# A change to a kernel

A Trainium2 kernel in raw Bass. Each change is traced through the code before it is run; then its result is given, and at the end why.

## The inputs

From the reference program:

~~~python
D_MODEL = 1024
BATCH = 1
SEQ = 1024
DEPTH = 1
DEC_BATCH = 8
DEC_SEQ = 4
PAST_LEN = 8192
PAGE_SIZE = 128
BRANCH_WIDTH = D_MODEL // 2
N_BRANCHES = 3
CONV_A_WIDTH = 31
CONV_A_GROUPS = 8
SGU_CHUNK = 128
SGU_HEADS = 8
CONV_C_WIDTH = 3
N_GROUPS = 4
EXPERTS_PER_GROUP = 8
N_EXPERTS = N_GROUPS * EXPERTS_PER_GROUP
TOP_K = 2
D_FF_EXPERT = D_MODEL // 2
MOE_BLOCK = 128
IN_COLS = 7 * BRANCH_WIDTH + N_BRANCHES * D_MODEL
EPS = 1e-6
kernel_name = "hybrid_conv_sgu_shortconv_hmoe_step"
_drawn_inputs = setup_inputs
def setup_inputs(seed: int = 0) -> dict:
    key = jax.random.key(seed)
    k = jax.random.split(key, 30)
    L, D, W, E, F = DEPTH, D_MODEL, BRANCH_WIDTH, N_EXPERTS, D_FF_EXPERT
    f32 = jnp.float32
    def nrm(i, shape, s):
        return jax.random.normal(k[i], shape, f32) * s
    return {
        "x_prompt": nrm(0, (BATCH, SEQ, D), 1.0),
        "x_sample": nrm(1, (DEC_BATCH, DEC_SEQ, D), 1.0),
        "c_prompt": nrm(2, (BATCH, D), 1.0),
        "c_sample": nrm(3, (DEC_BATCH, D), 1.0),
        "state_conv_a": nrm(4, (L, DEC_BATCH, CONV_A_WIDTH - 1, W), 0.5),
        "state_conv_c": nrm(5, (L, DEC_BATCH, CONV_C_WIDTH - 1, W), 1.0),
        "norm1_g": 1.0 + nrm(6, (L, D), 0.02),
        "norm2_g": 1.0 + nrm(7, (L, D), 0.02),
        "w_ada": nrm(8, (L, D, 6 * D), 0.3 * D ** -0.5),
        "b_ada": nrm(9, (L, 6 * D), 0.02),
        "w_in": nrm(10, (L, D, IN_COLS), D ** -0.5),
        "a_dw_w": nrm(11, (L, CONV_A_WIDTH, W), CONV_A_WIDTH ** -0.5),
        "a_dw_b": nrm(12, (L, W), 0.02),
        "a_norm_g": 1.0 + nrm(13, (L, W), 0.02),
        "a_norm_b": nrm(14, (L, W), 0.02),
        "b_norm_g": 1.0 + nrm(15, (L, W), 0.02),
        "b_norm_b": nrm(16, (L, W), 0.02),
        "b_spatial_w": nrm(17, (L, SGU_HEADS, SGU_CHUNK, SGU_CHUNK), SGU_CHUNK ** -0.5),
        "b_spatial_b": 1.0 + nrm(18, (L, SGU_HEADS, SGU_CHUNK), 0.02),
        "c_conv_w": nrm(19, (L, CONV_C_WIDTH, W), CONV_C_WIDTH ** -0.5),
        "w_branch": nrm(20, (L, N_BRANCHES, W, D), W ** -0.5),
        "w_out": nrm(21, (L, D, D), D ** -0.5),
        "w_router_g": nrm(22, (L, D, N_GROUPS), D ** -0.5),
        "b_router_g": nrm(23, (L, N_GROUPS), 0.01),
        "w_router_e": nrm(24, (L, D, E), D ** -0.5),
        "b_router_e": nrm(25, (L, E), 0.01),
        "w1": nrm(26, (L, E, D, F), D ** -0.5),
        "w3": nrm(27, (L, E, D, F), D ** -0.5),
        "w2": nrm(28, (L, E, F, D), F ** -0.5),
        "final_norm_g": 1.0 + nrm(29, (D,), 0.02),
    }
def setup_inputs(seed=0):
    import zlib
    import numpy as np
    out = dict(_drawn_inputs(seed))
    spreads = {}
    factors = {'norm2_g': 6.913,
     'a_dw_b': 8.0,
     'a_norm_g': 8.0,
     'a_norm_b': 8.0,
     'b_norm_g': 2.907,
     'b_norm_b': 2.8,
     'b_spatial_b': 8.0,
     'b_router_g': 8.0,
     'b_router_e': 8.0,
     'final_norm_g': 2.92}
    for name, (base, spread) in spreads.items():
        noise = np.random.default_rng([zlib.crc32(name.encode()), seed]).standard_normal(out[name].shape)
        drawn = base * np.exp(spread * noise) if base else spread * noise
        out[name] = __import__('jax').numpy.asarray(drawn.astype(out[name].dtype))
    for name, factor in factors.items():
        out[name] = (out[name] * factor).astype(out[name].dtype)
    return out
~~~

## The kernel

This version passes the check below. Parts that the changes do not touch are left out, as marked.

~~~python
import numpy as np
import concourse.bass as bass
from concourse import mybir
from contextlib import ExitStack
F32 = mybir.dt.float32
F32R = mybir.dt.float32r
BF16 = mybir.dt.bfloat16
I32 = mybir.dt.int32
U32 = mybir.dt.uint32
ALU = mybir.AluOpType
ACT = mybir.ActivationFunctionType
AX = mybir.AxisListType
P = 128
D = 1024
KD = D // P
W = D // 2
CW = W // P
SEQ, NS, TS = 1024, 8, 4
SMP = NS * TS
HALF = SEQ // 2
PT = HALF // P
TOK = SEQ + SMP
NT = 2 * PT + 1
KA, KC = 31, 3
HA, HC = KA - 1, KC - 1
HEADS = 8
# ... lines 27 to 46 left out
AS, CS = HA + TS, HC + TS
NPAR = KA + KC + 3 + NS * HC
PAR_B, PAR_G, PAR_S, PAR_H = KA + KC, KA + KC + 1, KA + KC + 2, KA + KC + 3
N_PAR = 25
N_RT = 14
N_CONST = 17
COL = dict(a_val=0, a_gt=W, b_u=2 * W, b_v=3 * W, c_b=4 * W, c_c=5 * W, c_h=6 * W, gates=7 * W)
def build(nc, x_prompt, x_sample, c_prompt, c_sample, state_conv_a, state_conv_c, norm1_g, norm2_g,
# ... lines 55 to 59 left out
    with ctx:
        def sem(name):
            return ctx.enter_context(nc.semaphore(name))
        mod_dram = nc.dram_tensor("mod_rows", (9, 6 * D), F32, kind="Internal").ap()
# ... lines 64 to 112 left out
        a_in = sb("a_in", [P, CW, HA + HALF + NS * AS])
# ... lines 114 to 124 left out
        a_tail = sb("a_tail", [P, CW, HA + SMP])
# ... lines 126 to 128 left out
        wsT = sb("wsT", [P, HEADS, P])
        wsS = sb("wsS", [SMP, HEADS, SMP])
# ... lines 131 to 133 left out
        parT = sb("parT", [P, CW, NPAR])
# ... lines 135 to 166 left out
        modr, o = at("modr", [9, 2, 512], F32, o)
        assert o <= act1_end
        csig, o = at("csig", [9, D], F32, ures_at)
        parr, o = at("parr", [NPAR, W], F32, o)
        n1r, o = at("n1r", [KD, P], F32, o)
        hist, o = at("hist", [HA * TS, 2, W], F32, o)
        wsr, o = at("wsr", [P, HEADS, P], F32, o)
# ... lines 174 to 238 left out
        par_in, c_in = sem("par_in"), sem("c_in")
# ... lines 240 to 243 left out
        consts = sem("consts")
        csig_ok, sic_ok = sem("csig_ok"), sem("sic_ok")
        modr_ok = sem("modr_ok")
        modt_ok = sem("modt_ok")
        mod_out = [sem(f"mod_out{s}") for s in range(2)]
        aux_ok = sem("aux_ok")
        bd_in = sem("bd_in")
        q_ready = [sem(f"q_ready{s}") for s in range(2)]
# ... lines 252 to 260 left out
        bb_ok, bhi_ok, blo_ok = sem("bb_ok"), sem("bhi_ok"), sem("blo_ok")
        cnv_ok, cnvp_ok = sem("cnv_ok"), sem("cnvp_ok")
        asq_ok, rs_ok, ay_ok, af_ok, ahi_ok, alo_ok = (
            sem(n) for n in ("asq_ok", "rs_ok", "ay_ok", "af_ok", "ahi_ok", "alo_ok"))
        macc_ok = sem("macc_ok")
        ot_ok = sem("ot_ok")
        xres_in = sem("xres_in")
        x1_sq = sem("x1_sq")
        h2_last = [sem(f"h2_last{s}") for s in range(2)]
        ab_in, abs_in = sem("ab_in"), sem("abs_in")
        h2_ok, h2_out, x1_out = sem("h2_ok"), sem("h2_out"), sem("x1_out")
        st_out = sem("st_out")
        block = ctx.enter_context(nc.Block())
        H2 = TM // 2
        def zv(s, g):
            return z[s][:, 0, 0:HALF] if g == 0 else z[s][:, :, 0:H2]
        def tv(ap, g):
            return ap[:, 0:HALF] if g == 0 else ap[:, 0:TM].rearrange("p (b t) -> p b t", b=2)
        def chunk(t, i):
            return t[:, i, :] if isinstance(i, int) else \
                t[:, bass.ds(i, 1), :].rearrange("p o t -> p (o t)")
        def zparts(s, g):
            return [(z[s][:, 0, 0:HALF], 0, HALF)] if g == 0 else \
                [(z[s][:, 0, 0:H2], 0, H2), (z[s][:, 1, 0:HALF - H2], H2, HALF)]
        def zsample(s):
            return z[s][:, 1, HALF - H2:H2]
        def halves(g):
            return [(0, 0, HALF)] if g == 0 else [(0, 0, H2), (1, H2, TM)]
        def seqs(ap):
            return ap.rearrange("p (n t) -> p n t", n=NS)
        def item_no(g, u, s):
            return NI * g + 2 * u + s
        def split_no(g, u, s):
            return NSPLIT * g + 2 * u + s
        def slot_use(g, u):
            return NI // 2 * g + u
        def first(u):
            return u if isinstance(u, int) else u.min_val
        QFILL, QUSE, qn, qf = {}, {}, [0, 0], [0, 0]
        def use(s, *name):
# ... lines 301 to 313 stand in the diff
            if g:
                for i in range(PT):
                    use(0, "h2T", 0, i), use(1, "lg", 0, i)
            else:
                use_ada(range(4, 12))
            for i in range(CW):
                use(0, "vT", g, i)
            for t in range(PT + g):
                use(t % 2, "sp", g, t)
            if g:
                use(0, "stA"), use(1, "stC")
            for c in range(CW):
                use(c % 2, "mu", g, c)
            use(1, "var", g)
            for c in range(CW):
                use(c % 2, "bc", g, c)
            if g == 0:
                for t in range(PT):
                    use(t % 2, "xT", 1, t)
            use(0, "oT", g, 0), use(1, "oT", g, 1)
            if g == 0:
                use(0, "xT", 1, PT)
            for n in range(2, KD):
                use(n % 2, "oT", g, n)
        for i in range(PT + 1):
            use(0, "h2T", 1, i), use(1, "lg", 1, i)
        use(0, "rank"), use(1, "cnt"), use(0, "tb"), use(1, "pos"), use(1, "list")
        def q_wait_free(pe, *name, more=0):
            s, n = QUSE[name]
            if n:
                pe.wait_ge(q_free[s], n + more)
            return s
        def q_wait_ready(eng, *name, more=0):
            s, n = QFILL[name]
            eng.wait_ge(q_ready[s], n + 1 + more)
            return s
        def q_wait_read(eng, *name, more=0):
            s, n = QUSE[name]
            eng.wait_ge(q_free[s], n + 1 + more)
        def before_wait(eng, n):
# ... lines 354 to 555 left out
        def moe_tensor(pe):
            s = q_wait_free(pe, "rank")
# ... lines 558 to 564 left out
            last.then_inc(q_ready[s], 1)
            s = q_wait_free(pe, "cnt")
            for t in range(NT):
                last = pe.matmul(q[s][0:NE, 0, 0:1], ohs[:, t, :], oneb[:, 0:1], start=(t == 0), stop=(t == NT - 1))
            last.then_inc(q_ready[s], 1)
            s = q_wait_free(pe, "tb")
# ... lines 571 to 576 left out
            last.then_inc(q_ready[s], 1)
            s = q_wait_free(pe, "pos")
            pe.wait_ge(row_ok, 1)
            pe.matmul(q[s][0:NE, 0, 0:1], trif[:], rowc[:], start=True, stop=True).then_inc(q_ready[s], 1)
            s = q_wait_free(pe, "list")
            pe.wait_ge(xls_ok, 1)
            pe.matmul(q[s][0:1, 0, 0:MAXX + 1], onef[:, 0:1], xls[:], start=True, stop=True).then_inc(q_ready[s], 1)
# ... lines 584 to 625 left out
        def moe_scalar(act):
# ... lines 627 to 646 left out
            act.dma_start(g2b[:, 0, :], mod_dram[0:1, 5 * D:6 * D].to_broadcast([P, D])).then_inc(f_par, 16)
            for n_ in range(NS):
                act.dma_start(g2b[n_ * TS:(n_ + 1) * TS, 1, :],
                              mod_dram[1 + n_:2 + n_, 5 * D:6 * D].to_broadcast([TS, D])).then_inc(f_par, 16)
# ... lines 651 to 863 left out
        def _(sp):
# ... lines 865 to 874 left out
            def load_ada(j):
                s = j % 2
                if j >= 2:
                    q_wait_ready(sp, "ada", j - 2)
                sp.dma_start(ada[:, s, :, :], ada_v[:, :, j * 512:(j + 1) * 512]).then_inc(ada_in[s], 16)
                if j >= 2:
                    sp.wait_ge(modr_ok, j - 1)
                sp.dma_start(badar[:, s, :], b_ada[0:1, j * 512:(j + 1) * 512].to_broadcast([9, 512])
                             ).then_inc(bada_in[s], 16)
            for j in range(4):
                load_ada(j)
            for g in range(2):
                load(g, 0, 0, cols_of("a_gt", 0))
                load(g, 0, 1, cols_of("a_val", 0))
                with sp.Fori(1, CW) as i:
                    load(g, i, 0, cols_of("a_gt", i))
                    load(g, i, 1, cols_of("a_val", i))
                for n in range(3 * CW):
                    if g == 0 and n == 2:
                        for j in range(4, 12):
                            load_ada(j)
                    load(g, (C0 + n) // 2, n % 2, cols_of(("c_h", "c_c", "c_b")[n % 3], n // 3))
                with sp.Fori(0, CW) as i:
                    load(g, i + B0 // 2, 0, cols_of("b_v", i))
                    load(g, i + B0 // 2, 1, cols_of("b_u", i))
                for b, n0 in ((NB_C, GC0), (NB_B, GB0), (NB_A, GA0)):
                    with sp.Fori(0, KD) as i:
                        load(g, i + n0 // 2, 0, cols_of("gates", i + b * KD))
                        load(g, i + n0 // 2, 1, w_br_v[:, b, :, bass.ds(i * P, P)], CW)
                load(g, O0 // 2, 0, w_out_v[:, :, 0:P])
                load(g, O0 // 2, 1, w_out_v[:, :, P:2 * P])
                with sp.Fori(1, KD // 2) as i:
                    for s in range(2):
                        load(g, i + O0 // 2, s, w_out_v[:, :, bass.ds(i * (2 * P) + s * P, P)])
            moe_sync(sp)
        @block.gpsimd
        def _(pool):
            def x_load(g, t):
                s, rows = x_slot(g, t), dict(tiles(g))[t]
                if XUSE[g, t]:
# ... lines 915 to 922 stand in the diff
            pool.drain()
            pool.memset(blk2[:], 0.0).then_inc(consts, 1)
            pool.drain()
            pool.wait_ge(consts, 3)
            pool.affine_select(out=ident[:], in_=ident[:], compare_op=ALU.not_equal, fill=1.0, base=0,
                               pattern=[[-1, P]], channel_multiplier=1).then_inc(consts, 1)
            pool.drain()
            for h in range(2):
                pool.memset(blk64[64 * h:64 * h + 64, 64 * h:64 * h + 64], 1.0 / 64).then_inc(consts, 1)
                pool.drain()
                pool.memset(blk2[64 * h:64 * h + 64, h:h + 1], 1.0 / 64).then_inc(consts, 1)
                pool.drain()
            pool.memset(a_in[:, :, 0:HA], 0.0).then_inc(consts, 1)
            pool.drain()
            pool.memset(p_in[:, 0:HC], 0.0).then_inc(consts, 1)
            pool.drain()
            pool.memset(wsS[:], 0.0).then_inc(consts, 1)
            pool.drain()
# ... lines 941 to 946 stand in the diff
            pool.drain()
            pool.memset(tinit[:], OOB).then_inc(rt_const, 1)
            pool.drain()
            pool.memset(tri[:], 1.0).then_inc(rt_const, 1)
            pool.drain()
            pool.memset(oneb[:], 1.0).then_inc(rt_const, 1)
            pool.drain()
            pool.memset(trif[:], 1.0).then_inc(rt_const, 1)
            pool.drain()
            pool.memset(onef[:], 1.0).then_inc(rt_const, 1)
            pool.drain()
            pool.wait_ge(rt_const, 5)
            pool.dma_start(table.rearrange("(p n) o -> p (n o)", p=P), tinit[:]).then_inc(tab_out, 16)
            for m, n in ((tri, P), (trif, NE)):
                pool.affine_select(out=m[:], in_=m[:], compare_op=ALU.is_gt, fill=0.0, base=0,
                                   pattern=[[1, n]], channel_multiplier=-1).then_inc(rt_const, 1)
                pool.drain()
            pool.iota(io32[:], pattern=[[1, NE]], base=0, channel_multiplier=0,
                      allow_small_or_imprecise_dtypes=True).then_inc(rt_const, 1)
            pool.drain()
            pool.iota(io16[:], pattern=[[1, MAXX]], base=0, channel_multiplier=0,
                      allow_small_or_imprecise_dtypes=True).then_inc(rt_const, 1)
            pool.drain()
            pool.iota(thr[:], pattern=[[P, NBLK - 1]], base=P, channel_multiplier=0,
                      allow_small_or_imprecise_dtypes=True).then_inc(rt_const, 1)
            pool.drain()
            pool.iota(bval[:], pattern=[[NE, NBLK - 1]], base=NE, channel_multiplier=1,
                      allow_small_or_imprecise_dtypes=True).then_inc(rt_const, 1)
            pool.drain()
            pool.iota(io128[:], pattern=[[1, P]], base=0, channel_multiplier=0,
                      allow_small_or_imprecise_dtypes=True).then_inc(rt_const, 1)
            pool.drain()
            pool.iota(valf[:], pattern=[[TPAD, 2], [P, NT]], base=-OOB, channel_multiplier=1,
                      allow_small_or_imprecise_dtypes=True).then_inc(rt_const, 1)
# ... lines 981 to 989 stand in the diff
                    for n in range(NS):
                        pool.dma_start(wsS[n * TS:(n + 1) * TS, :, n * TS:(n + 1) * TS],
                                       wsT[0:TS, :, 0:TS]).then_inc(bd_in, 16)
            def tail_out(g, t, rows, s=0):
                r0 = t * P + g * PT * P
                pool.dma_start(x1_dram[bass.ds(r0, rows), :], chunk(xres, t)[0:rows, :]).then_inc(x1_out, 16)
                n_ = before_wait(pool, PT * g + t + 1)
                pool.wait_ge(h2_ok, n_)
                pool.dma_start(h2_dram[bass.ds(r0, rows), :], h2s[s][0:rows, :]
                               ).then_inc(h2_last[s] if g else h2_out, 16)
            def conv_taps(g):
                q_wait_read(pool, "par")
                q_wait_read(pool, "hist")
                pool.wait_ge(z_free[1], slot_use(g, CW - 1) + 1)
                pool.wait_ge(x_sq, (PT, 2 * PT + 1)[g])
                if g:
                    pool.wait_ge(alo_ok, CW)
                pool.wait_ge(hlo_ok, (PT, 2 * PT + 1)[g])
                samples = a_in[:, 2:4, HA + HALF:].rearrange("p c (n t) -> p c n t", t=AS)
                def product(k):
                    for c in range(2):
                        wt, bias = parT[:, 2 + c, k:k + 1], parT[:, 2 + c, PAR_B:PAR_B + 1]
                        parts = [(a_in[:, 2 + c, k:k + HALF], conv[:, 2 + c, 0:HALF] if k == 0 else
                                  xs[:, k % 2, c * HALF:(c + 1) * HALF])]
                        if g:
                            parts.append((samples[:, c, :, k:k + TS], seqs(conv[:, 2 + c, HALF:TM]) if k == 0 else
                                          seqs(tap_s[:, k % 2, c, :])))
                        for x, out in parts:
                            if k == 0:
                                pool.tensor_scalar(out, x, wt, bias, ALU.mult, ALU.add)
                            else:
                                pool.tensor_scalar(out, x, wt, None, ALU.mult)
                product(0)
                product(1)
                for k in range(1, KA):
                    pool.drain()
                    if k + 1 < KA:
                        product(k + 1)
                    if g:
# ... lines 1029 to 1034 left out
            for g in range(2):
                conv_taps(g)
                if g == 1:
                    pool.wait_ge(vn_ok, 2 * PT + 1)
                    pool.dma_start(new_v_sample[0].rearrange("n t c -> (n t) c"), v_tok[0:SMP, PT, :]).then_inc(v_out, 16)
                    pool.dma_start(new_a_sample[0, :, 0:HA - TS, :], state_conv_a[0, :, TS:HA, :]).then_inc(st_out, 16)
                    q_wait_read(pool, "stA")
                    q_wait_read(pool, "stC")
                    pool.dma_start(new_a_prompt[0, 0], xs[0:HA, 0, 0:W]).then_inc(st_out, 16)
                    pool.dma_start(new_c_prompt[0, 0], xs[0:HC, 1, 0:W]).then_inc(st_out, 16)
                    for n in range(NS):
                        pool.dma_start(new_a_sample[0, n, HA - TS:HA, :], xs[n * TS:(n + 1) * TS, 0, W:D]).then_inc(st_out, 16)
                        pool.dma_start(new_c_sample[0, n], xs[n * TS + TS - HC:(n + 1) * TS, 1, W:D]).then_inc(st_out, 16)
# ... lines 1048 to 1051 left out
                if g == 0:
                    for t, _ in tiles(1):
                        x_load(1, t)
                    for s in range(2):
                        pool.wait_ge(mod_out[s], 16 * 6)
                pool.wait_ge(item_mm, item_no(g, GA0 // 2, 0))
                pool.dma_start(B2[:], mod_dram[0:1, 3 * D:4 * D].to_broadcast([P, D])).then_inc(ab_in, 16)
                pool.dma_start(A2[:], mod_dram[0:1, 4 * D:5 * D].to_broadcast([P, D])).then_inc(ab_in, 16)
                if g:
                    pool.wait_ge(alo_ok, 2 * CW)
                    for k, off in enumerate((3, 4)):
                        for n in range(NS):
                            pool.dma_start(xs_s[n * TS:(n + 1) * TS, k * D:(k + 1) * D],
                                           mod_dram[1 + n:2 + n, off * D:(off + 1) * D].to_broadcast([TS, D])
                                           ).then_inc(abs_in, 16)
                q_wait_read(pool, "oT", g, KD - 1)
                if g == 0:
                    with pool.Fori(0, PT) as t:
                        tail_out(0, t, P)
            for t, rows in tiles(1):
                tail_out(1, t, rows, t % 2)
            moe_gpsimd(pool)
        @block.scalar
        def _(act):
            act.dma_start(crow[0:1, :], c_prompt).then_inc(c_in, 16)
            act.dma_start(crow[1:9, :], c_sample).then_inc(c_in, 16)
            def par(dst, src):
                act.dma_start(dst, src).then_inc(par_in, 16)
            par(parr[0:KA, :], a_dw_w[0])
            par(parr[KA:PAR_B, :], c_conv_w[0])
            for r, v in ((PAR_B, a_dw_b), (PAR_G, a_norm_g), (PAR_S, a_norm_b)):
                par(parr[r:r + 1, :], v)
            par(parr[PAR_H:NPAR, :], state_conv_c[0].rearrange("n h c -> (n h) c"))
            par(n1r[:], norm1_g[0].rearrange("(k p) -> k p", p=P))
            for a in range(2):
                par(hist[:, a, :], state_conv_a[0, a * TS:(a + 1) * TS].rearrange("n h c -> (n h) c"))
            par(wsr[:], b_spatial_w[0].rearrange("h t s -> t h s"))
            for h in range(HEADS):
                par(s_bias[64 * (h % 2):64 * (h % 2) + 64, h // 2, :], b_spatial_b[0, h:h + 1, :].to_broadcast([64, P]))
            par(bn_g[:], b_norm_g.to_broadcast([P, W]))
            par(bn_b[:], b_norm_b.to_broadcast([P, W]))
            par(n2_b[:], norm2_g.to_broadcast([P, D]))
            par(rb[:, 0:NG], b_router_g.to_broadcast([P, NG]))
            par(rb[:, NG:NR], b_router_e.to_broadcast([P, NE]))
            par(rw[:, :, 0:NG], w_router_g[0].rearrange("(k p) c -> p k c", p=P))
            par(rw[:, :, NG:NR], w_router_e[0].rearrange("(k p) c -> p k c", p=P))
            act.wait_ge(c_in, 32)
            act.activation(csig[:], crow[:], ACT.Sigmoid).then_inc(csig_ok, 1)
            def x_square(g, t):
# ... lines 1101 to 1107 stand in the diff
                               accum_out=ssq[0:rows, n:n + 1]).then_inc(x_sq, 1)
            def h_round(g, t):
                rows = dict(tiles(g))[t]
                q_wait_read(act, "xT", g, t)
                if g and t == 0:
                    act.wait_ge(item_mm, item_no(0, O0 // 2, 0))
                act.activation(h_hi[:, :, t * P:t * P + rows], h_wide(g, t)[:, :, 0:rows], ACT.Copy).then_inc(hhi_ok, 1)
            def w_round(g, u, s, kn=KD):
                act.wait_ge(w_in_sem[s], slot_use(g, u) * 16 + 16)
                if g or first(u):
                    act.wait_ge(item_mm, item_no(g, u, s) - 1)
                act.activation(w_hi[s][:, 0:kn, :], w_raw[s][:, 0:kn, :], ACT.Copy).then_inc(whi_ok, 1)
            for t in range(PT):
                x_square(0, t)
            s = q_wait_ready(act, "par")
            act.activation(parT[:], q[s][:, 0, 0:CW * 64].rearrange("p (c n) -> p c n", n=64)[:, :, 0:NPAR],
                           ACT.Copy).then_inc(q_free[s], 1)
            s = q_wait_ready(act, "n1")
            act.activation(n1T[:], q[s][:, 0, 0:KD], ACT.Copy).then_inc(q_free[s], 1)
            s = q_wait_ready(act, "hist")
            for c in range(CW):
                last = act.activation(
                    a_in[:, c, HA + HALF:].rearrange("p (n t) -> p n t", t=AS)[:, :, 0:HA],
                    q[s][:, c // 2, (c % 2) * 240:(c % 2) * 240 + 240].rearrange("p (n h) -> p n h", h=HA), ACT.Copy)
            last.then_inc(q_free[s], 1)
            s = q_wait_ready(act, "ws")
            act.activation(wsT[:], q[s][:, :, :].rearrange("p b (h t) -> p (b h) t", t=P), ACT.Copy).then_inc(q_free[s], 1)
            q_wait_read(act, "par")
            q_wait_read(act, "ws")
            act.activation(p_hist[:], parT[:, :, PAR_H:NPAR], ACT.Copy).then_inc(aux_ok, 1)
            w_round(0, 0, 0)
            w_round(0, 0, 1)
            for t in range(PT):
                h_round(0, t)
            def tail_squares(g):
                q_wait_read(act, "oT", g, KD - 1)
                if g:
                    q_wait_read(act, "lg", 0, PT - 1)
                for t, rows in tiles(g):
                    if t:
# ... lines 1148 to 1154 left out
            for g in range(2):
# ... lines 1156 to 1220 left out
                if g == 0:
                    for s in range(2):
                        act.wait_ge(mod_out[s], 16 * 6)
# ... lines 1224 to 1229 left out
                if g:
                    act.wait_ge(cnvp_ok, 2)
                    for k, rows in ((0, HA), (1, HC)):
# ... lines 1233 to 1304 left out
        def _(dve):
# ... lines 1306 to 1324 left out
            def x_norm(g, t):
                n, rows = XN[g, t], dict(tiles(g))[t]
                dve.wait_ge(x_sq, n + 1)
                v, y, tm = (a[0:rows, n:n + 1] for a in (nv, ny, nt_))
                dve.tensor_scalar(v, ssq[0:rows, n:n + 1], 1.0 / D, EPS, ALU.mult, ALU.add)
                rsqrt(y, v, tm)
                dve.drain()
                x = x_stage(g, t)[0:rows, :]
                dve.tensor_scalar(x, x, y, None, ALU.mult).then_inc(x_n, 1)
            def x_mod(g, t):
                h = h_wide(g, t)
                s = q_wait_ready(dve, "xT", g, t)
                ps = q[s][:, :, :].rearrange("p b (k t) -> p (b k) t", t=P)
                if t < PT:
                    for k in range(KD):
                        last = dve.tensor_scalar(h[:, k, :], ps[:, k, :], modT[:, KD + k, 0:1], modT[:, k, 0:1],
                                                 ALU.mult, ALU.add)
                else:
                    for k in range(KD):
                        dve.tensor_tensor(seqs(h[:, k, 0:SMP]), seqs(ps[:, k, 0:SMP]),
                                          modT[:, KD + k, 1:9].unsqueeze(2).to_broadcast([P, NS, TS]), ALU.mult)
                    dve.drain()
                    for k in range(KD):
                        last = dve.tensor_tensor(seqs(h[:, k, 0:SMP]), seqs(h[:, k, 0:SMP]),
                                                 modT[:, k, 1:9].unsqueeze(2).to_broadcast([P, NS, TS]), ALU.add)
                last.then_inc(q_free[s], 1)
            def x_low(g, t):
                rows = dict(tiles(g))[t]
                dve.wait_ge(hhi_ok, XN[g, t] + 1)
                if g and t == 0:
                    dve.wait_ge(item_mm, item_no(0, O0 // 2, 0))
                tt(h_lo[:, :, t * P:t * P + rows], h_wide(g, t)[:, :, 0:rows],
                   h_hi[:, :, t * P:t * P + rows].bitcast(F32), ALU.subtract).then_inc(hlo_ok, 1)
            dve.wait_ge(csig_ok, 1)
            tt(crow[:], crow[:], csig[:], ALU.mult).then_inc(sic_ok, 1)
            s = q_wait_ready(dve, "sic")
            dve.tensor_copy(sicT[:], q[s][:, 0, 0:KD * 9].rearrange("p (k n) -> p k n", n=9)).then_inc(q_free[s], 1)
            def ada_piece(j):
                dve.wait_ge(bada_in[j % 2], 16 * (j // 2 + 1))
                if j >= 2:
                    dve.wait_ge(mod_out[j % 2], 16 * (j // 2))
                    if j - 2 < 6:
                        q_wait_ready(dve, "modT", j - 2)
                s = q_wait_ready(dve, "ada", j)
                tt(modr[:, j % 2, :], q[s][0:9, 0, :], badar[:, j % 2, :], ALU.add).then_inc(modr_ok, 1)
                if j < 6:
# ... lines 1371 to 1380 stand in the diff
                dve.tensor_scalar(modT[:, KD + k, :], modT[:, KD + k, :], 1.0, n1T[:, k:k + 1], ALU.add, ALU.mult)
            dve.drain()
            w_low(0, 0, 0)
            w_low(0, 0, 1)
            x_mod(0, 0)
            for t in range(PT):
                if t + 1 < PT:
                    x_mod(0, t + 1)
                x_low(0, t)
            def smp_in(ap, seq, h):
                return ap.rearrange("p (n t) -> p n t", t=seq)[:, :, h:seq]
            def conv_taps(g, c, k, first_tap=False):
                src = chunk(a_in, c)
                wt = parT[:, c, k:k + 1] if isinstance(k, int) else parT[:, c, bass.ds(k, 1)]
                parts = [(conv[:, c, 0:HALF], src[:, bass.ds(k, HALF)])]
                if g:
                    parts.append((seqs(conv[:, c, HALF:TM]),
                                  src[:, HA + HALF:].rearrange("p (n t) -> p n t", t=AS)[:, :, bass.ds(k, TS)]))
                dve.drain()
                for out, x in parts:
                    if first_tap:
                        last = dve.tensor_scalar(out, x, wt, parT[:, c, PAR_B:PAR_B + 1], ALU.mult, ALU.add)
                    else:
                        last = dve.scalar_tensor_tensor(out, x, wt, out, ALU.mult, ALU.add)
                return last
            def tail_h2(g, t, rows=P, factors=None):
                scale, shift = factors or (A2, B2)
                if g == 0:
                    if first(t):
                        dve.wait_ge(h2_out, t * 16)
                        q_wait_ready(dve, "h2T", g, 0, more=t - 1)
                elif t < 2:
                    dve.wait_ge(h2_out, PT * 16)
                    q_wait_ready(dve, "h2T", 0, PT - 1)
                else:
                    dve.wait_ge(h2_last[t % 2], t // 2 * 16)
                    q_wait_ready(dve, "h2T", 1, t - 2)
                h = h2s[t % 2 if g else 0][0:rows, :]
                y = r2y[0:rows, t:t + 1] if isinstance(t, int) else r2y[0:rows, bass.ds(t, 1)]
# ... lines 1420 to 1435 left out
            for g in range(2):
                T = TG[g]
                def a_chunk(i):
# ... lines 1439 to 1443 left out
                    if g:
                        tt(smp_in(dst[:, HA + HALF:], AS, HA), seqs(zsample(s)), seqs(sig[:, HALF:TM]), ALU.mult)
                    for src, t0, t1 in zparts(s, g):
                        last = tt(dst[:, HA + t0:HA + t1], src, sig[:, t0:t1], ALU.mult)
# ... lines 1448 to 1451 left out
                    dve.tensor_copy(tail[:, 0:HA], dst[:, HALF:HALF + HA])
                    if g:
                        dve.tensor_copy(seqs(tail[:, HA:]), smp_in(dst[:, HA + HALF:], AS, HA))
                if g == 0:
                    dve.wait_ge(consts, N_CONST)
                    q_wait_read(dve, "hist")
# ... lines 1458 to 1461 left out
                    for j in range(4, 12):
                        ada_piece(j)
                else:
                    dve.tensor_copy(a_in[:, :, 0:HA], a_tail[:, :, 0:HA])
# ... lines 1466 to 1473 left out
                def c_chunk(i, u, s0, taps):
# ... lines 1475 to 1495 left out
                    for k in range(KC):
# ... lines 1497 to 1500 left out
                        if g:
                            parts.append((seqs(cv[:, HALF:TM]),
                                          p_in[:, HC + HALF:].rearrange("p (n t) -> p n t", t=CS)[:, :, k:k + TS]))
# ... lines 1504 to 1592 left out
                def spatial(t, rows=P):
# ... lines 1594 to 1600 left out
                    else:
                        for c in range(CW):
                            last = tt(seqs(tmp[:, c, :]), seqs(src[:, c, :]),
                                      s_bias[:, c:c + 1, 0:TS].to_broadcast([P, NS, TS]), ALU.add)
# ... lines 1605 to 1674 left out
                if g == 0:
                    x_norm(1, 0)
                    x_norm(1, 1)
                gated(NB_A, GA0, KD - 1, None)
                def out_smp(j, s):
# ... lines 1680 to 1684 left out
                    tt(seqs(ot[s][:, HALF:TM]), seqs(zsample(s)), g1.unsqueeze(2).to_broadcast([P, NS, TS]),
# ... lines 1686 to 1697 left out
                if g == 0:
# ... lines 1699 to 1702 left out
                    x_norm(1, 2)
                    x_norm(1, 3)
                    x_mod(1, 2)
                    x_mod(1, 3)
                    x_low(1, 2)
                    x_low(1, 3)
                    x_norm(1, 4)
                out_smp(0, 0)
                out_smp(0, 1)
                dve.wait_ge(xres_in, 16 * (PT + g * (PT + 1)))
                out_add(0, 0)
                out_smp(1, 0)
                out_add(0, 1)
                out_smp(1, 1)
                if g == 0:
                    x_mod(1, 4)
                    x_low(1, 4)
                with dve.Fori(2, KD // 2) as j:
                    out_add(j - 1, 0)
                    out_smp(j, 0)
                    out_add(j - 1, 1)
                    out_smp(j, 1)
                out_add(KD // 2 - 1, 0)
                out_add(KD // 2 - 1, 1)
                if g == 0:
                    w_low(1, 0, 0)
                    w_low(1, 0, 1)
            tail_start(1)
            for t in range(PT):
                tail_h2(1, t)
                if t:
                    tail_logits(1, t - 1)
            dve.wait_ge(abs_in, 16 * 2 * NS)
            scale = xs_s[:, D:2 * D]
            dve.scalar_tensor_tensor(scale, scale, 1.0, n2_b[0:SMP, :], ALU.add, ALU.mult)
            dve.drain()
            tail_h2(1, PT, SMP, (scale, xs_s[:, 0:D]))
            tail_logits(1, PT - 1)
            tail_logits(1, PT, SMP)
            moe_vector(dve)
        @block.tensor
        def _(pe):
# ... lines 1745 to 1766 stand in the diff
                last = transposed(q[s][:, 0, 9 * k:9 * k + 9], crow[:, k * P:(k + 1) * P])
            last.then_inc(q_ready[s], 1)
            q_wait_read(pe, "sic")
            def ada_piece(j):
                if j:
                    pe.wait_ge(modr_ok, j)
                pe.wait_ge(ada_in[j % 2], 16 * (j // 2 + 1))
                for k in range(KD):
                    last = pe.matmul(q[0][0:9, 0, :], sicT[:, k, :], ada[:, j % 2, k, :], start=(k == 0), stop=(k == KD - 1))
                last.then_inc(q_ready[0], 1)
                if j < 6:
                    s = q_wait_free(pe, "modT", j)
                    pe.wait_ge(modr_ok, j + 1)
                    for c in range(4):
                        last = transposed(q[s][:, 0, 9 * c:9 * c + 9], modr[:, j % 2, c * P:(c + 1) * P])
# ... lines 1782 to 1787 stand in the diff
                for k in range(KD):
                    last = transposed(q[s][:, k // 4, (k % 4) * P:(k % 4) * P + rows], x_stage(g, t)[0:rows, k * P:(k + 1) * P])
                last.then_inc(q_ready[s], 1)
            pe.wait_ge(modr_ok, 4)
            for t in range(PT):
                x_transpose(0, t)
            def item(g, u, s, hi, lo, kn=KD):
                pe.wait_ge(wlo_ok, split_no(g, u, s) + 1)
                if g or first(u):
                    pe.wait_ge(z_free[s], slot_use(g, u))
                for b, t0, t1 in halves(g):
                    for k in range(kn):
                        out = z[s][:, b, 0:t1 - t0]
                        pe.matmul(out, w_hi[s][:, k, :], hi[:, k, t0:t1], start=(k == 0), stop=False)
                        pe.matmul(out, w_hi[s][:, k, :], lo[:, k, t0:t1], start=False, stop=False)
                        last = pe.matmul(out, w_lo[s][:, k, :], hi[:, k, t0:t1], start=False, stop=(k == kn - 1))
                last.then_inc(item_mm, 1)
            def h2_transpose(g, t, rows=P):
                s, n0 = QUSE["h2T", g, 0]
                pe.wait_ge(q_free[s], n0 + t)
                pe.wait_ge(h2_ok, t + (PT * g + 1))
                for k in range(KD):
                    last = transposed(q[s][:, k // 4, (k % 4) * P:(k % 4) * P + rows],
                                      h2s[t % 2 if g else 0][0:rows, k * P:(k + 1) * P])
                last.then_inc(q_ready[s], 1)
            def logits(g, t, rows=P):
                q_wait_read(pe, "h2T", g, 0, more=t)
                s, n0 = QUSE["lg", g, 0]
                pe.wait_ge(q_free[s], n0 + t)
                for k in range(KD):
                    last = pe.matmul(q[s][0:rows, 0, 0:NR], h2T[:, k, 0:rows], rw[:, k, :], start=(k == 0), stop=(k == KD - 1))
                last.then_inc(q_ready[s], 1)
            for g in range(2):
                T = TG[g]
                pe.wait_ge(hlo_ok, PT + g * (PT + 1))
                item(g, 0, 0, h_hi, h_lo)
                if g:
                    h2_transpose(0, 0)
                item(g, 0, 1, h_hi, h_lo)
# ... lines 1827 to 1835 left out
                if g == 0:
                    for j in range(4, 12):
                        if j == 4:
                            q_wait_free(pe, "ada", 4)
                        ada_piece(j)
                    pe.wait_ge(modr_ok, 12)
# ... lines 1842 to 1844 left out
                def v_chunk(i):
# ... lines 1846 to 1852 left out
                    last.then_inc(q_ready[s], 1)
# ... lines 1854 to 1865 left out
                def spatial(t, rows=P):
                    s = q_wait_free(pe, "sp", g, t)
# ... lines 1868 to 1870 left out
                    for h in range(HEADS):
                        ws = wsT[:, h, :] if t < PT else wsS[:, h, :]
                        last = pe.matmul(q[s][64 * (h % 2):64 * (h % 2) + 64, 0, (h // 2) * rows:(h // 2 + 1) * rows],
                                         v_tok[0:rows, t, 64 * h:64 * h + 64], ws, start=True, stop=True)
                    last.then_inc(q_ready[s], 1)
# ... lines 1876 to 1882 left out
                if g:
                    for name, src, n in (("stA", a_tail, HA), ("stC", p_tail, HC)):
                        s = q_wait_free(pe, name)
# ... lines 1886 to 1888 left out
                        last.then_inc(q_ready[s], 1)
                def mean(c):
                    s = q_wait_free(pe, "mu", g, c)
# ... lines 1892 to 1895 left out
                    last.then_inc(q_ready[s], 1)
                def variance(cs):
                    s = q_wait_free(pe, "var", g)
# ... lines 1899 to 1903 left out
                    last.then_inc(q_ready[s], 1)
                def spread(c):
                    s = q_wait_free(pe, "bc", g, c)
# ... lines 1907 to 1912 left out
                    last.then_inc(q_ready[s], 1)
# ... lines 1914 to 1938 left out
                def out_transpose(j, s):
                    if isinstance(j, int):
                        q_wait_free(pe, "oT", g, 2 * j + s)
# ... lines 1942 to 1946 left out
                    last.then_inc(q_ready[s], 1)
# ... lines 1948 to 1977 left out
_OUTS = [(1, SEQ, D), (NS, TS, D), (1, 1, HA, W), (1, 1, HC, W), (1, NS, HA, W), (1, NS, HC, W), (1, NS, TS, W)]
# ... lines 1979 to 1992 left out
~~~

## The check

Each version is built for the chip and then run in the instruction-level simulator with its race detector on. The run must end, and the outputs must be finite and agree with the reference within bounds. A version can fail by a data race, a semaphore race, a deadlock, NaN or inf, wrong values, a read of memory that it has not written, or a refusal by the build. The simulator fills memory that was never written with NaN and refuses most reads of bytes that still belong to an earlier tile.

## Change 1, to the kernel above

~~~diff
--- before.py
+++ after.py
@@ -301,13 +301,14 @@
             QFILL[name], QUSE[name] = (s, qn[s]), (s, qf[s])
             qn[s] += 1
             qf[s] += name[0] != "ada"
-        use(0, "par"), use(1, "n1"), use(0, "hist"), use(1, "ws"), use(0, "sic")
+        use(0, "sic")
         def use_ada(js):
             for j in js:
                 use(0, "ada", j)
                 if j < 6:
                     use(1, "modT", j)
         use_ada(range(4))
+        use(0, "par"), use(1, "n1"), use(0, "hist"), use(1, "ws")
         for t in range(PT):
             use(t % 2, "xT", 0, t)
         for g in range(2):
@@ -915,8 +916,6 @@
                     gl, tl, _ = [k for k in XT if x_slot(*k[:2]) == s][XUSE[g, t] - 1]
                     pool.wait_ge(hlo_ok, XN[gl, tl] + 1)
                 pool.dma_start(x_stage(g, t)[0:rows, :], x_rows(g, t)).then_inc(x_in[s], 16)
-            for t in range(PT):
-                x_load(0, t)
             pool.memset(ident[:], 0.0).then_inc(consts, 1)
             pool.drain()
             pool.memset(blk64[:], 0.0).then_inc(consts, 1)
@@ -941,6 +940,13 @@
             for t_ in (rs_v, ssq, ssq2, mv, logit):
                 pool.memset(t_[:], 1.0).then_inc(consts, 1)
                 pool.drain()
+            for t in range(PT):
+                x_load(0, t)
+            def mod_store(j):
+                pool.wait_ge(modr_ok, j + 1)
+                pool.dma_start(mod_dram[:, j * 512:(j + 1) * 512], modr[:, j % 2, :]).then_inc(mod_out[j % 2], 16)
+            mod_store(0)
+            mod_store(1)
             pool.wait_ge(par_in, 16 * N_PAR)
             pool.affine_select(out=wsr[:], in_=wsr[:], compare_op=ALU.is_ge, fill=0.0, base=0,
                                pattern=[[0, HEADS], [-1, P]], channel_multiplier=1).then_inc(consts, 1)
@@ -981,9 +987,8 @@
             pool.drain()
             pool.iota(vali[:], pattern=[[TPAD, 2], [P, NT]], base=0, channel_multiplier=1).then_inc(rt_const, 1)
             pool.drain()
-            for j in range(12):
-                pool.wait_ge(modr_ok, j + 1)
-                pool.dma_start(mod_dram[:, j * 512:(j + 1) * 512], modr[:, j % 2, :]).then_inc(mod_out[j % 2], 16)
+            for j in range(2, 12):
+                mod_store(j)
                 if j == 3:
                     pool.wait_ge(aux_ok, 1)
                     pool.wait_ge(consts, N_CONST)
@@ -1101,7 +1106,7 @@
                 n, rows = XN[g, t], dict(tiles(g))[t]
                 act.wait_ge(x_in[x_slot(g, t)], 16 * (XUSE[g, t] + 1))
                 if n == 0:
-                    act.wait_ge(consts, N_CONST)
+                    act.wait_ge(consts, N_CONST - 1)
                 if n:
                     act.wait_ge(x_sq, n)
                 act.activation(x_dump(g)[0:rows, :], x_stage(g, t)[0:rows, :], ACT.Square,
@@ -1371,10 +1376,14 @@
                     s = q_wait_ready(dve, "modT", j)
                     dve.tensor_copy(modT[:, 4 * j:4 * j + 4, :], q[s][:, 0, 0:36].rearrange("p (k n) -> p k n", n=9)
                                     ).then_inc(q_free[s], 1)
-            for t in range(PT):
-                x_norm(0, t)
-            for j in range(4):
-                ada_piece(j)
+            ada_piece(0)
+            x_norm(0, 0)
+            x_norm(0, 1)
+            ada_piece(1)
+            x_norm(0, 2)
+            x_norm(0, 3)
+            ada_piece(2)
+            ada_piece(3)
             q_wait_read(dve, "n1")
             dve.drain()
             for k in range(KD):
@@ -1745,22 +1754,7 @@
             def transposed(out, src):
                 n = src.shape[0]
                 return pe.transpose(out, src, ident[0:n, 0:n])
-            pe.wait_ge(par_in, 16 * N_PAR)
-            pe.wait_ge(consts, N_CONST)
-            for c in range(CW):
-                last = transposed(q[0][:, 0, c * 64:c * 64 + NPAR], parr[:, c * P:(c + 1) * P])
-            last.then_inc(q_ready[0], 1)
-            transposed(q[1][:, 0, 0:KD], n1r[:]).then_inc(q_ready[1], 1)
-            s = q_wait_free(pe, "hist")
-            for c in range(CW):
-                for a in range(2):
-                    o = (c % 2) * 240 + a * HA * TS
-                    last = transposed(q[s][:, c // 2, o:o + HA * TS], hist[:, a, c * P:(c + 1) * P])
-            last.then_inc(q_ready[s], 1)
-            s = q_wait_free(pe, "ws")
-            for h in range(HEADS):
-                last = transposed(q[s][:, h // 4, (h % 4) * P:(h % 4 + 1) * P], wsr[:, h, :])
-            last.then_inc(q_ready[s], 1)
+            pe.wait_ge(consts, N_CONST - 1)
             s = q_wait_free(pe, "sic")
             pe.wait_ge(sic_ok, 1)
             for k in range(KD):
@@ -1782,6 +1776,25 @@
                     last.then_inc(q_ready[s], 1)
             for j in range(4):
                 ada_piece(j)
+            pe.wait_ge(par_in, 16 * N_PAR)
+            pe.wait_ge(consts, N_CONST)
+            s = q_wait_free(pe, "par")
+            pe.wait_ge(modr_ok, 4)
+            for c in range(CW):
+                last = transposed(q[s][:, 0, c * 64:c * 64 + NPAR], parr[:, c * P:(c + 1) * P])
+            last.then_inc(q_ready[s], 1)
+            s = q_wait_free(pe, "n1")
+            transposed(q[s][:, 0, 0:KD], n1r[:]).then_inc(q_ready[s], 1)
+            s = q_wait_free(pe, "hist")
+            for c in range(CW):
+                for a in range(2):
+                    o = (c % 2) * 240 + a * HA * TS
+                    last = transposed(q[s][:, c // 2, o:o + HA * TS], hist[:, a, c * P:(c + 1) * P])
+            last.then_inc(q_ready[s], 1)
+            s = q_wait_free(pe, "ws")
+            for h in range(HEADS):
+                last = transposed(q[s][:, h // 4, (h % 4) * P:(h % 4 + 1) * P], wsr[:, h, :])
+            last.then_inc(q_ready[s], 1)
             def x_transpose(g, t):
                 s, rows = q_wait_free(pe, "xT", g, t), dict(tiles(g))[t]
                 pe.wait_ge(x_n, XN[g, t] + 1)
~~~

### Trace

1. Hunks in the diff's order.
 - Slot table: "sic" becomes the first use of `q[0]`. "par", "n1", "hist", "ws" move behind `use_ada(range(4))`.
 - Pool: the four `x_load(0, t)` go from before the memsets to after them, followed by `mod_store(0)` and `mod_store(1)`, ahead of the `par_in` wait. The later loop becomes `range(2, 12)`.
 - Scalar: `x_square` waits for `consts` 16 instead of 17.
 - Vector: `x_norm(0, 0..3)` is interleaved with `ada_piece(0..3)`.
 - Tensor: it waits for `consts` 16, then runs sic and four ada pieces. The `par_in` and `consts` 17 waits and the par, n1, hist and ws transposes follow.

2. Does `consts` 16 mean what the waiters need? Increments by Pool: three memsets (3), ident's select (4), the two-trip loop (8), `a_in` (9), `p_in` (10), `wsS` (11), five memsets (16), `wsr`'s select (17). So 16 covers `ident` and `ssq`, and lacks only `wsr`. Sic reads `ident` and `crow`; `x_square` writes `ssq`, whose memset is among the 16. A `pool.drain()` stands between the increments, and only Pool makes them, so 16 names one point. `wsr` is read by the ws transposes, behind `pe.wait_ge(consts, N_CONST)`. Closed.

3. Slot numbers, run by hand.
 - sic: fill (0,0), use (0,0).
 - ada 0..3: fill (0,1) to (0,4), use (0,1), since ada does not advance `qf`.
 - modT 0..3: (1,0) to (1,3) for both.
 - par: fill (0,5), use (0,1). n1: (1,4), (1,4). hist: fill (0,6), use (0,2). ws: (1,5), (1,5).
 - Totals: `qn` = 7 and 6, `qf` = 3 and 6. The old order gave par, hist, sic plus four ada = 7 and 3, and n1, ws plus four modT = 6 and 6. Every later name keeps its number.

4. Do the increments arrive in that order? On TensorE: sic makes `q_ready[0]` 1, ada 0..3 make it 2 to 5, par 6, hist 7. On `q_ready[1]`: modT 1 to 4, n1 5, ws 6. Vector waits for ada 0 at 2 and ada 3 at 5; Scalar waits for par at 6, n1 at 5, hist at 7, ws at 6. SP's `q_wait_ready(sp, "ada", j - 2)` for j=2 is `q_ready[0]` >= 2, ada 0 itself. All agree.

5. Can a PSUM slot be overwritten before it is read? Ada does not increment `q_free`, so par's wait `q_free[0]` >= 1 says only that sic was read. The added `pe.wait_ge(modr_ok, 4)` orders par behind Vector's read of ada 3. n1 waits for `q_free[1]` >= 4, four modT copies. hist waits for `q_free[0]` >= 2, Scalar's par copy. ws waits for 5, n1's copy. Ada j waits for `modr_ok` >= j, so `q[0]` was read. Ada 0 follows `q_wait_read(pe, "sic")`. xT 0 waits for `q_free[0]` >= 3 and xT 1 for `q_free[1]` >= 6, hist and ws read. Bank sharing between engines is therefore always separated.

6. Could different increments meet one `q_free` wait? `q_free[0]` is raised by Vector (sic), then Scalar (par, hist). Par's increment needs par's fill, which followed the wait for 1. On `q_free[1]` Scalar's n1 needs a fill that followed the wait for 4. The incrementers are chained, so no substitution is possible.

7. Does Pool now block something it must serve? It issues four `x_load` first. Might one wait on `hlo_ok`? In the old position such a wait would have stood before every `consts` increment, on which `x_low` depends, and the passing version could not have ended; so the `XUSE` of tiles 0 to 3 is 0. Then `mod_store(0)` needs `modr_ok` 1: ada 0, sic, `csig_ok`, `c_in`, `consts` 16, all available, none needing Pool further. `mod_store(1)` needs `modr_ok` 2; before ada 1 Vector runs `x_norm(0, 0)` and `(0, 1)`, which need `x_sq` 1 and 2, hence `x_in` and `consts` 16, already served.

8. Vector, j=2: `mod_out[0]` >= 16 comes from `mod_store(0)`, before Pool's `par_in` wait. j=3: `mod_out[1]` >= 16 from `mod_store(1)`. `modr_ok` 4 is reached without par. Then par, n1, hist, ws, `aux_ok`. Pool's stop at j == 3 for `aux_ok` follows `mod_store(2)` and `mod_store(3)`. Ada 4 needs `mod_out[0]` >= 32, from store 2. Vector's `q_wait_read(dve, "n1")` needs `q_free[1]` >= 5; Scalar reaches n1 after four squares and par, neither of which needs Vector beyond ada 3. No cycle.

9. `modr` reuse: piece 2 overwrites slot 0 after `mod_out[0]` >= 16 and `q_wait_ready(dve, "modT", 0)`, so both readers are done. Store 2 is issued only after `modr_ok` 3, later than store 0's full 16, so two DMAs do not share that semaphore in flight; the DMA page of the Trainium skill warns of that case. `modT` is rescaled after `dve.drain()` as before.

10. Did a lost wait guard a buffer? Scalar's squares may now overlap the `par_in` DMAs. Their destinations are still live after 17 in the old order, when squares ran beside the par transposes, so `x_dump(0)` could not share them. Old squares did all finish before `ada_piece(0)` wrote `modr` and `modT`; now squares can overlap those. Whether `x_dump(0)` shares bytes with `modr` stands in left-out lines. `x_stage` was live while `modr` was written in the old order too, up to `x_transpose`, so those are separate.

11. Later reads of `parr`, `hist`, `wsr`: does anything overwrite them sooner now? The first printed large writer afterwards is `x_mod(0, 0)`, behind xT's fill. The PSUM page of the Trainium skill says matmuls complete in program order, and ws precedes xT on TensorE. Closed. `load_ada(2)` now runs earlier, but writes `ada` slot 0, which was already in use from the start.

12. `x_norm` between ada pieces uses column `n` of `nv`, `ny`, `nt_` and drains inside; ada's operands are unrelated. No new operand form appears, nor any space growth.

13. Weighing: the counts, slots and wait chains all close. The riskiest new access is the par transpose into `q[0]` straight after ada 3, closed by `pe.wait_ge(modr_ok, 4)`. The remaining doubt is the unseen place of `x_dump(0)` against `modr`, which would be a data race. The forecast is a pass.

Verdict before the run: it passes the check (chance of passing: 86 in 100).

### Result

The version passed the check.

## Why change 1 passed

A near version deadlocked:

~~~text
DeadlockException: Deadlock detected!
simulate(): machine quiescent with 16 timeline(s) still parked — deadlock:
  Core 0: DVE waits for ACT, ACT waits for PL, PL waits for DVE.
  The program has branches, so an instruction said to be still to come may never run.
  Core 0: DVE is stuck at I-2904 (TensorScalarPtr, kernel.py:1334): x_sq (Sem130) is 0 and must be >= 1. ACT I-1738 (Activation, kernel.py:1112) would add 1, but ACT is stuck at it; 8 more instructions would add to it.
[cut]
~~~

From that version to this one:

~~~diff
--- before.py
+++ after.py
@@ -1107,5 +1107,5 @@
                 act.wait_ge(x_in[x_slot(g, t)], 16 * (XUSE[g, t] + 1))
                 if n == 0:
-                    act.wait_ge(consts, N_CONST)
+                    act.wait_ge(consts, N_CONST - 1)
                 if n:
                     act.wait_ge(x_sq, n)
~~~

The place most easily broken is the ring that the early stores create. Pool now issues `mod_store(0)` and `mod_store(1)` before `pool.wait_ge(par_in, 16 * N_PAR)`, so the 17th increment of `consts`, the select on `wsr`, comes after `modr_ok` 2. That value needs Vector's `ada_piece(1)`, which now stands behind `x_norm(0, 0)` and `x_norm(0, 1)`. Those wait for `x_sq` 1 and 2 from Scalar's `x_square`.

`act.wait_ge(consts, N_CONST - 1)` keeps the ring open. The first 16 increments all precede the stores, and they cover the memset of `ssq`, the one constant printed in the `activation` of `x_square`. Only `wsr` is missing, and its TensorE reader still waits for `N_CONST`.

The near version kept `N_CONST` there. Its message matches: DVE is stuck at `x_sq` 0 needing 1, ACT holds that increment, ACT waits for PL, and PL waits for DVE. The printed part does not name Pool's instruction; likely it is `mod_store(1)`, since `ada_piece(0)` precedes `x_norm(0, 0)`.

The deciding rule comes from the code and the message: a wait must not ask for an increment that its own engine queue places behind work depending on what the waiter does after that wait. In the kernel before the change, all stores came after the 17th increment.

The trace in hindsight. The forecast was right. Step 7 decided it, following Pool's `mod_store(1)` through `x_norm(0, 0)` and `x_norm(0, 1)` to `x_sq` and `consts` 16; step 2 showed that 16 covers `ssq` and lacks only `wsr`. The recounted totals, 7 and 3 on slot 0 and 6 and 6 on slot 1, agree. One step is wrong in part. Step 11 calls `x_mod(0, 0)` the first large writer, but `w_round(0, 0, 0)` on Scalar and `w_low(0, 0, 0)` on Vector stand before it. It also missed that SP's `load(0, 0, 0)`, behind `load_ada(3)`, waits there only for ada 1 and `modr_ok` 2, which now come before the par, hist and ws transposes and formerly came after them. Its conclusion held in the simulator, as the clean race check shows. Step 10 left the place of `x_dump(0)` against `modr` to left-out lines; the clean race check settles that doubt for the simulator only, and a chip run is not run. Step 7's zero `XUSE` for the first four tiles was inferred, and the run that ended agrees with it.

To carry over. When stores are moved ahead of a constant on the same queue, recount for every waiter of that constant's semaphore which increments now stand behind the stores, and follow what the stores wait for back to that waiter.
